# A change to a kernel

A Trainium2 kernel in raw Bass. Each change is traced through the code before it is run; then its result is given, and at the end why.

## The inputs

From the reference program:

~~~python
D_MODEL = 1024
BATCH = 1
SEQ = 256
DEPTH = 2
HEAD_DIM = 64
DIL_GROUPS = ((128, 1), (512, 4), (2048, 16))
HEADS_PER_DIL_GROUP = 4
N_HEADS_A = HEADS_PER_DIL_GROUP * len(DIL_GROUPS)
N_HEADS_B = 6
N_HEADS_C = 6
N_HEADS = N_HEADS_A + N_HEADS_B + N_HEADS_C
MIX_WIDTH = N_HEADS * HEAD_DIM
WIDTH_A = HEADS_PER_DIL_GROUP * HEAD_DIM
WIDTH_B = N_HEADS_B * HEAD_DIM
WIDTH_C = N_HEADS_C * HEAD_DIM
ROPE_DIM = HEAD_DIM // 4
ROPE_THETA = 500000.0
MOBA_BLOCK = 256
MOBA_TOPK = 3
MOBA_QCHUNK = 32
SB_QBLOCK = 128
D_FF = 4 * D_MODEL
N_BRANCHES = 3
NORM_EPS = 1e-6
IN_COLS = 3 * MIX_WIDTH + N_BRANCHES * D_MODEL
GRID_W = 64
CTX_LEN = 256
MIX_WIDTH_2 = D_MODEL
GROUP_WIDTH = MIX_WIDTH_2 // 2
N_Q_HEADS = GROUP_WIDTH // HEAD_DIM
N_KV_HEADS = N_Q_HEADS // 4
KV_WIDTH = N_KV_HEADS * HEAD_DIM
HYENA_WIDTH = GROUP_WIDTH
HYENA_ORDER = 2
HYENA_SHORT_CONV = 3
HYENA_EMB = 33
HYENA_HIDDEN = 64
HYENA_DECAY_TARGET = 1e-2
HYENA_SHORT_DECAY_PCT = 0.3
Q_BLOCK = 128
def setup_inputs(seed=0):
    out = dict(first_inputs(seed))
    for name, value in second_inputs(seed + 1).items():
        if name != "x":
            out[name + "_2"] = value
    return out
def setup_inputs(seed=0):
    import zlib
    import numpy as np
    out = dict(_drawn_inputs(seed))
    spreads = {}
    factors = {'glob_q_norm_2': 8.0,
     'glob_k_norm_2': 8.0,
     'hy_conv_b_2': 2.932,
     'win_q_norm_2': 8.0,
     'win_k_norm_2': 8.0,
     'win_sink_2': 8.0,
     'nat_q_norm_2': 8.0,
     'nat_k_norm_2': 8.0,
     'nat_rpb_2': 36.111}
    for name, (base, spread) in spreads.items():
        noise = np.random.default_rng([zlib.crc32(name.encode()), seed]).standard_normal(out[name].shape)
        drawn = base * np.exp(spread * noise) if base else spread * noise
        out[name] = jnp.asarray(drawn.astype(out[name].dtype))
    for name, factor in factors.items():
        out[name] = (out[name] * factor).astype(out[name].dtype)
    return out
~~~

## The kernel

This version passes the check below. Parts that the changes do not touch are left out, as marked.

~~~python
import math
from contextlib import ExitStack
import numpy as np
import concourse.bass as bass
from concourse import mybir
F32 = mybir.dt.float32
F32R = mybir.dt.float32r
ACT = mybir.ActivationFunctionType
ALU = mybir.AluOpType
AX_X = mybir.AxisListType.X
P = 128
SEQ = 256
D = 1024
KD = D // P
TILES = SEQ // P
DH = 64
SCALE = DH ** -0.5
EPS = 1e-6
NEG = -1e30
LAYERS = 2
# ... lines 21 to 31 left out
QH = 8
# ... lines 33 to 35 left out
HY = 512
HY_CH = 3 * HY // P
HID, EMB = 64, 33
NA_ROWS, NA_COLS, GRID_W = 8, 16, 64
ROWS = SEQ // GRID_W
# ... lines 41 to 49 left out
BANKS = 8
ANY_BANK = tuple(range(BANKS))
ATTENTION_BANKS = (0, 1, 2, 3, 4)
GATE_BANKS = (5, 6, 7)
# ... lines 54 to 116 left out
def units_of_block2(layer):
    if layer == 0:
        return [("G", 2 * p + side, t) for p in range(QH // 2) for t in range(T4) for side in range(2)]
    return [(k, 2 * p + side, t) for k in ("W", "N") for p in range(QH // 2) for t in range(TILES) for side in range(2)]
# ... lines 121 to 135 left out
class Signal:
    def __init__(self, sem, keys):
        self.sem = sem
        self.value = {k: n + 1 for n, k in enumerate(keys)}
        self.count = 0
    def at(self, *key):
        return self.sem, self.value[key]
    def by(self, *key):
        self.count += 1
        assert self.value[key] == self.count, (self.sem, key)
        return self.sem, self.count
class Steps:
    def __init__(self, eng, sem):
        self.eng, self.sem, self.n, self.last = eng, sem, 0, None
# ... lines 150 to 155 left out
    def settle(self):
        self.eng.wait_ge(*self.last)
def two_blocks(nc, A, C, out):
    ctx = ExitStack()
    with ctx:
        def sb(name, shape):
            return ctx.enter_context(nc.sbuf_tensor(name, shape, F32))
        def sem(name):
            return ctx.enter_context(nc.semaphore(name))
# ... lines 165 to 167 left out
        X = sb("X", [P, T4, D])
# ... lines 169 to 173 left out
        stat = sb("stat", [P, 4, 4, 2])
# ... lines 175 to 184 left out
        sink = sb("sink", [P, QH])
        sink_neg = sb("sink_neg", [P, QH])
# ... lines 187 to 198 left out
        rel_rows = nc.dram_tensor("rel_rows", (GRID_W, QH * REL_R, GRID_W), F32, kind="Internal").ap()
# ... lines 200 to 211 left out
        at = [0]
        S = carve(at, 2, 768)
        PT = carve(at, 2, 768)
# ... lines 215 to 224 left out
        at = [qkv_at + 2 * FF // P * SEQ]
# ... lines 226 to 245 left out
        at = [base]
# ... lines 247 to 262 left out
        PT2 = carve([4 * N4], 2, N4)
# ... lines 264 to 267 left out
        at = [base]
        Z = carve(at, T4, HY)
# ... lines 270 to 274 left out
        at = [q_at]
# ... lines 276 to 278 left out
        at = [29 * D]
# ... lines 280 to 299 left out
        at = [base + 8 * D]
# ... lines 301 to 315 left out
        at[0] = 24 * D
        wgT = carve([wq_at + 1024], 4, SEQ)
        ngT = carve([nk_at + 1024], 4, SEQ)
# ... lines 319 to 324 left out
        o3T = carve([wq_at], QH // 2, SEQ)
        y3T = carve([nk_at], QH // 2, SEQ)
        oT3r = in_acts(base + 6144, 2, 4, SEQ)
        yT3r = in_acts(base + 4096, 2, 4, SEQ)
# ... lines 329 to 333 left out
        bank_filled = [sem(f"bank_filled{b}") for b in range(BANKS)]
        bank_emptied = [sem(f"bank_emptied{b}") for b in range(BANKS)]
# ... lines 336 to 341 stand in the diff
        context_loaded = sem("context_loaded")
        ident_loaded = sem("ident_loaded")
# ... lines 344 to 366 left out
        b1u = [(l, u) for l in range(LAYERS) for u in range(len(units_of_block1()))]
        b2u = [(2 + l, u) for l in range(LAYERS) for u in range(len(units_of_block2(l)))]
        kinds = {(l, u): units_of_block1()[u][0] for l, u in b1u}
        kinds |= {(l, u): units_of_block2(l - 2)[u][0] for l, u in b2u}
        softs = [k for k in b1u + b2u if kinds[k] != "C"]
        sticks = [k for k in b1u if kinds[k] == "C"]
        ones_set = sem("ones_set")
        x_added = Signal(sem("x_added"), [("context",), (5,), (6,)])
        squares_ready = Signal(sem("squares_ready"), [(t,) for t in range(TILES)])
        gained_sum = Signal(sem("gained_sum"), [(5,)])
        rstd_ready = Signal(sem("rstd_ready"), [(n,) for n in NORMS])
# ... lines 378 to 384 stand in the diff
        heads_squared = Signal(sem("heads_squared"), HEADS_OF)
        heads_ready = Signal(sem("heads_ready"), HEADS_OF)
        cond_ready = sem("cond_ready")
        cond_ready_s = Signal(cond_ready, [("sum",), ("done",)])
        ada_ready = Signal(sem("ada_ready"), [(l,) for l in range(LAYERS)])
        sin_in_range = Signal(sem("sin_in_range"), [(0,), (1,)])
        taps_scaled = Signal(sem("taps_scaled"), [(od, d, t) for od in range(2) for d in range(2) for t in range(TILES)])
        taps_squared = Signal(sem("taps_squared"), [(0,), (1,)])
        taps_mixed = Signal(sem("taps_mixed"), [(0,), (1,)])
        spectra_ready = Signal(sem("spectra_ready"), [(0,), (1,)])
        silu_used = Signal(sem("silu_used"), [(0,)])
        pool_step = sem("pool_step")
        bias_masked = sem("bias_masked")
        spectrum_ready = Signal(sem("spectrum_ready"), [(o, s) for o in range(2) for s in range(2)])
        rsqrt_guess = Signal(sem("rsqrt_guess"), [(n,) for n in NORMS])
        probs_ready = Signal(sem("probs_ready"), [k for k in softs if kinds[k] != "G"])
        softplus_part = Signal(sem("softplus_part"), sticks)
        stick_weights = Signal(sem("stick_weights"), sticks)
        heads_guess = Signal(sem("heads_guess"), HEADS_OF)
        cond_exp = Signal(sem("cond_exp"), [(0,)])
        sin_ready = Signal(sem("sin_ready"), [(0,), (1,)])
        taps_guess = Signal(sem("taps_guess"), [(0,), (1,)])
        conv_begun = Signal(sem("conv_begun"), [(c,) for c in range(HY_CH)])
        silu_exp = Signal(sem("silu_exp"), [(l, c) for l in range(LAYERS) for c in range(8)])
        gates_of = [(l, n) for l in range(LAYERS) for n in range(6 * TILES)]
        gate_logged = Signal(sem("gate_logged"), gates_of)
# ... lines 411 to 419 stand in the diff
        uses = [0] * BANKS
        opened = [-1] * BANKS
        HALVES = half_list()
        half_at = {k: n for n, k in enumerate(HALVES)}
        loads_of = [2 if k[0] == "out" or by_features(k) else 1 for k in HALVES]
        quarters = [k + (q,) for k in HALVES if k[0] != "ada" for q in range(2)]
        quarter_at = {k: n for n, k in enumerate(quarters)}
        last_use = {}
        half_used = {}
        ended_in = {}
        logged_by = {}
        high_done = {}
        position = {}
        def bank(*key):
            return banks[number[key][0]]
        def filled(*key):
            b, n = number[key]
            return bank_filled[b], n + 1
        def emptied(*key):
            b, n = number[key]
            return bank_emptied[b], n + 1
        def x_group(name, l, t, c):
            return (name, l, c, t) if name == "wo" else (name, l, t, c)
        def down_quarter(l, k):
            return quarter_at["down", l, k // 4, k // 2 % 2, k % 2]
        def half_is_loaded(n):
# ... lines 446 to 451 stand in the diff
            width = 512 if key[0] == "in2" and key[2] == 1 else QUARTER
            return raw[:, h % SLOTS, q * width:(q + 1) * width], w_high[:, n % SPLITS, 0:width], w_low[:, n % SPLITS, 0:width]
        class Splits:
            def __init__(self, one):
                self.one, self.n = one, 0
            def due(self, *key, ahead=0):
                p = position[key] + ahead
                while self.n < len(quarters) and (self.n < SPLITS or position[self.n - SPLITS] <= p):
                    self.next()
# ... lines 461 to 465 left out
        def _(pe):
            mm, tr = nc.tensor.matmul, nc.tensor.transpose
            counts = {"used": 0, "order": 0}
            def open_bank(*key, among=ANY_BANK):
                b = min(among, key=lambda x: opened[x])
                number[key] = (b, uses[b])
                if uses[b]:
                    pe.wait_ge(bank_emptied[b], uses[b])
                uses[b] += 1
                opened[b] = max(opened) + 1
                return banks[b]
            def close_bank(ins, *key):
                ins.then_inc(filled(*key)[0], 1)
                counts["order"] += 1
# ... lines 480 to 486 stand in the diff
                if group:
                    last_use[n] = filled(*group)
# ... lines 489 to 511 left out
            def x_transposes(n, banks_of, *added):
                for group in added:
                    pe.wait_ge(*emptied(*group))
# ... lines 515 to 522 left out
            def tokens_by_features(slab, name, acts, tiles, width=512, among=ANY_BANK, ready=None, during=None):
                group = (name,) + slab[1:]
# ... lines 525 to 544 left out
            def run(steps):
                for _ in steps:
                    pass
# ... lines 548 to 589 left out
            for l in range(LAYERS):
# ... lines 591 to 662 left out
                def second(u):
                    kind, h, t = U[u]
                    if kind == "C":
                        pe.wait_ge(*stick_summed.at(l, u))
                        sp = PT[:, u % 2, 384:768]
# ... lines 668 to 740 left out
                for c in range(2):
                    for k in range(KD):
# ... lines 743 to 750 left out
                        for t in range(TILES):
                            group = ("y", l, c, t, br)
                            first, end = k == kinds_k[br][0], k == kinds_k[br][-1]
# ... lines 754 to 786 left out
                for c in range(2):
                    for t in range(TILES):
                        open_bank("down", l, t, c)
                    for k in range(FF // P):
# ... lines 791 to 801 left out
                        for t in range(TILES):
                            group = ("down", l, t, c)
# ... lines 804 to 808 left out
            def gate_rows(l, sequences):
                pe.wait_ge(*ada_ready.at(l))
                for s in range(sequences):
                    for c in range(2):
                        o = open_bank("gateB", l, s, c)
                        for k in range(4):
                            gate = ada_t[:, l, 2 * KD + 4 * c + k, s:s + 1].to_broadcast([P, P])
                            ins = mm(o[:, k * P:(k + 1) * P], gate, ident[:, :], start=True, stop=True)
# ... lines 817 to 821 left out
            def project2(l, j, tiles):
                run(tokens_by_features(("in2", l, j), "in2", layer_rows(l), tiles, width=IN2[j][1] - IN2[j][0]))
# ... lines 824 to 830 stand in the diff
                        ins = product(o[:, 0:n], (wh[:, k, :], wl[:, k, :]), (rows[:, 0, k, 0:n], rows[:, 1, k, 0:n]),
                                      k == 0, k == KD - 1)
                        if k == KD - 1:
                            close_bank(ins, *group)
                            end_quarter(key, ins, *group)
                            ended_in.setdefault((2 + l, "at"), []).append(group)
                        yield
# ... lines 838 to 844 stand in the diff
                    close_bank(ins, "heads", l, j, b)
            def turn_late_heads(j, b):
# ... lines 847 to 850 left out
            def attention2(l, filler, per_pair):
                U = units_of_block2(l)
                def scores(i):
                    u = 2 * i
                    kind, h, t = U[u]
                    first = SEQ if kind == "G" and t >= TILES else 0
                    if kind == "G":
                        if t == 0:
                            pe.wait_ge(*emptied("heads", 0, 1, h // 4))
                            pe.wait_ge(*emptied("heads", 0, 0, h // 2))
                    elif u == 0 or U[u - 1][0] != kind:
                        for j, n in {"W": ((0, 2), (1, 2)), "N": ((2, 2), (3, 4))}[kind]:
                            for b in range(n):
                                pe.wait_ge(*emptied("heads", 1, j, b))
# ... lines 865 to 881 left out
                def second(u):
                    pe.wait_ge(*probs_at(2 + l, u))
                    o = open_bank("p", 2 + l, u, 0, among=ATTENTION_BANKS)
                    for n, _ in enumerate(blocks_of(u)):
                        ins = tr(o[:, n * P:(n + 1) * P], S4[:, u % 4, n * P:(n + 1) * P], ident[:, :])
                    close_bank(ins, "p", 2 + l, u, 0)
                def values(i):
                    u = 2 * i
                    kind = U[u][0]
                    if i == 0 or U[u - 1][0] != kind:
                        for tt in range(T4):
# ... lines 893 to 899 stand in the diff
                        for side in range(2):
                            h = U[u + side][1]
                            if kind == "G":
                                v = kv2[:, b, (KVH + h // 4) * DH:(KVH + h // 4 + 1) * DH]
                            elif kind == "W":
                                v = kv3[:, b, (KVH + h // 4) * DH:(KVH + h // 4 + 1) * DH]
                            else:
# ... lines 907 to 913 stand in the diff
                    ended_in[(2 + l, "at")] = []
                    if i < PAIRS:
# ... lines 916 to 919 left out
                    if l == 1 and i in late_heads:
                        for group in late_heads[i]:
# ... lines 922 to 926 left out
            def out2(l, tiles, first, second, ready=None):
                acts = lambda k, t: tiles_of(first)(k, t) if k < 4 else tiles_of(second)(k - 4, t)
                for c in range(2):
                    run(tokens_by_features(("out2", l, c), "out2", acts, tiles, ready=None if c else ready))
            def part_of_tiles(slab, name, acts, tiles, ready=None, during=None):
                for k in range(KD):
# ... lines 933 to 939 left out
                    for t in tiles:
                        group = (name,) + slab[1:] + (t,)
# ... lines 942 to 1006 left out
            for c in range(HY_CH):
                pe.wait_ge(*emptied("in2f", 0, c))
# ... lines 1009 to 1054 left out
            pe.wait_ge(*low_ready.at("o2"))
            pe.wait_ge(*low_ready.at("y"))
# ... lines 1057 to 1064 left out
                part_of_tiles(("out2", 0, c), "out2", outs, (2, 3))
                part_of_tiles(("out2", 0, c), "out2", outs, (0, 1), during=turn_context if c else None)
# ... lines 1067 to 1074 left out
                    turn_heads(1, 0, lambda c, t: wq[:, t, c * P:(c + 1) * P], 4, TILES, 2)
            run(tokens_by_features(("in2", 1, 4), "in2", layer_rows(1), range(T4), during=turn_window_queries))
            def fill1():
# ... lines 1078 to 1085 stand in the diff
            A_ = nc.scalar.activation
            with nc.allow_non_contiguous_dma("a small vector, once"):
                act.dma_start(g_cols[:, 0, 0, :], A["norm_mix"][0].rearrange("(k p) -> p k", p=P)).then_inc(first_gain_loaded, 16)
# ... lines 1089 to 1114 left out
            def round_weights(n):
                src, high, _ = raw_quarter(n)
                if n == 0:
                    act.wait_ge(first_quarter_loaded, 16)
                else:
                    act.wait_ge(*half_is_loaded(half_at[quarters[n][:4]]))
# ... lines 1121 to 1124 left out
            def copy_out(dst, src, *key, scale=1.0):
                splits.due(*key)
                act.wait_ge(*filled(*key))
                run(A_(dst, src, ACT.Copy, scale=scale), emptied(*key))
            taken = [0]
            def take_high(ins, *key):
                taken[0] += 1
                run(ins, (high_taken, taken[0]))
                high_done[key] = (high_taken, taken[0])
# ... lines 1134 to 1143 left out
            def softmax_exp(l, u, width, src, kind, scale):
                act.wait_ge(*bias_ready.at(l, u))
# ... lines 1146 to 1152 left out
            for l in range(LAYERS):
# ... lines 1154 to 1190 left out
                def take_values(u):
                    kind, h, t = U[u]
                    first = {"A": 0, "B": 2, "C": 5}[kind] * P + h * DH
                    act.wait_ge(*filled("o", l, u))
                    if kind == "C":
                        run(A_(o_tok[:, :, first:first + DH], bank("o", l, u)[:, 0:2 * DH].rearrange("p (t n) -> p t n", t=TILES),
                               ACT.Copy), emptied("o", l, u))
                    else:
                        act.wait_ge(*sum_inverted.at(l, u))
                        run(A_(o_tok[:, t, first:first + DH], bank("o", l, u)[:, 0:DH], ACT.Copy, scale=stat[:, u % 4, 2, 1:2]),
                            emptied("o", l, u))
# ... lines 1202 to 1213 left out
                def gate_log_step():
# ... lines 1215 to 1217 left out
                    act.wait_ge(*emptied("gate", l, 9 + n // TILES, n % TILES))
# ... lines 1219 to 1307 left out
            def take_features(l, key):
                c = key[2]
                splits.due(*key)
                if l == 0 and c < HY_CH:
                    act.wait_ge(*filled(*key))
                    run(A_(uc[:, c, :], bank(*key)[:, :], ACT.Identity, scale=conv_w[:, 1, c:c + 1], bias=conv_w[:, 3, c:c + 1]),
                        conv_begun.by(c))
                else:
                    n, dst = (N4, (ag, hg)) if l == 0 else (SEQ, (wgT, ngT))
                    c -= HY_CH
                    act.wait_ge(*filled(*key))
                    run(A_(dst[c // 4][:, c % 4, :], bank(*key)[:, 0:n], ACT.Exp, scale=-1.0), silu_exp.by(l, c))
# ... lines 1320 to 1329 left out
            def attention2(l):
                U = units_of_block2(l)
                def spread_sums(i):
# ... lines 1333 to 1335 left out
                    run(A_(spread[:, :], bank("o", 2 + l, i)[:, P:2 * P], ACT.Copy), sum_spread.by(2 + l, i))
                for i in range(PAIRS + 1):
                    if i >= 2:
# ... lines 1339 to 1347 stand in the diff
                        act.wait_ge(*bias_ready.at(2 + l, u))
# ... lines 1349 to 1369 stand in the diff
            for t in (2, 3, 0, 1):
                copy_out(q2[:, t, :], bank("in2", 0, 0, t)[:, :], "in2", 0, 0, t)
            splits.due("in2", 0, 0, 1, ahead=1)
            heads_rsqrt(0, 0, T4 * QH)
            for t in range(T4):
                copy_out(kv2[:, t, :], bank("in2", 0, 1, t)[:, 0:256], "in2", 0, 1, t)
# ... lines 1376 to 1379 left out
            for j, n in ((1, KVH), (0, QH // 2)):
                for b in range(n):
                    act.wait_ge(*filled("heads", 0, j, b))
# ... lines 1383 to 1399 left out
            def take_hyena(chunks):
                for c in chunks:
                    dst = (Z, G1)[c // 4][:, :, c % 4 * P:(c % 4 + 1) * P]
# ... lines 1403 to 1409 left out
            act.wait_ge(*out_gated.at("o2"))
            act.wait_ge(*filled("nyq", 1))
            take_high(A_(oT2r[:, 0], oT2, ACT.Copy), "o2")
            for s in range(2):
                for c2 in range(2):
                    cols = slice(s * SEQ, (s + 1) * SEQ)
                    act.wait_ge(*out_gated.at("y", s, c2))
# ... lines 1417 to 1440 left out
            for t in range(TILES):
                copy_out(nq[:, t, :], bank("in2", 1, 2, t)[:, :], "in2", 1, 2, t)
# ... lines 1443 to 1446 left out
            for b in range(2):
                take_head_high(0, b)
# ... lines 1449 to 1455 stand in the diff
            run = Steps(dve, vector_step)
            V = nc.vector
            def newton(v, y, t, width=None):
# ... lines 1459 to 1462 left out
                run(V.tensor_scalar(t, t, -0.5, 1.5, ALU.mult, ALU.add))
                run.settle()
            def norm_finish(n, tiles, xn, x0=0, also=None):
# ... lines 1466 to 1472 left out
                if also is not None:
                    run(V.tensor_tensor(y, y, also, ALU.mult))
                    run.settle()
                if xn is None:
                    return
                for tt in range(tiles):
# ... lines 1479 to 1487 stand in the diff
                run(V.tensor_tensor(x[:, 1][k], value, x[:, 0][k].bitcast(F32), ALU.subtract), signal)
            def norm_evacuate(n, which, l, banks_of, due=True):
                for b in banks_of:
                    if due:
                        splits.due("hT", n, b)
                    dve.wait_ge(*high_done["hT", n, b])
# ... lines 1494 to 1522 left out
            def sequence_evacuate(n, l, s, dst, tmp, banks_of=range(4)):
                run.settle()
                for b in banks_of:
                    splits.due("hT", n, b)
                    dve.wait_ge(*high_done["hT", n, b])
# ... lines 1528 to 1554 left out
            for l in range(LAYERS):
# ... lines 1556 to 1602 left out
                def invert_sum(u):
                    if U[u][0] != "C":
                        st = stat[:, u % 4, :, :]
                        dve.wait_ge(*probs_ready.at(l, u))
                        run(V.reciprocal(st[:, 2, 1:2], st[:, 2, 0:1]), sum_inverted.by(l, u))
# ... lines 1608 to 1617 left out
                for u in range(len(U) + 1):
                    if u < len(U):
                        kind, h, t = U[u]
                        st = stat[:, u % 4, :, :]
# ... lines 1622 to 1656 left out
                    if u < len(U):
                        if kind == "C":
                            sp = PT[:, u % 2, 384:768]
# ... lines 1660 to 1670 left out
                    run(V.tensor_scalar(cond_e[:, :, :], cond_e[:, :, :], 1.0, None, ALU.add), cond_ready_s.by("sum"))
# ... lines 1672 to 1675 left out
                for b in range(4):
                    splits.due("oT", l, b)
                    dve.wait_ge(*filled("oT", l, 3))
                    dve.wait_ge(*high_done["oT", l, b])
# ... lines 1680 to 1683 left out
                def take_merged(c):
                    for b in range(2 * c, 2 * c + 2):
                        splits.due("mT", l, b)
                        dve.wait_ge(*high_done["mT", l, b])
# ... lines 1688 to 1692 left out
                for c in range(2):
                    cols = slice(c * 512, (c + 1) * 512)
                    for br in range(3):
                        for t in range(TILES):
# ... lines 1697 to 1699 left out
                            dst = merged[:, t, cols] if br == 0 else gated[:, t, :]
# ... lines 1701 to 1734 left out
                for m in range(16):
# ... lines 1736 to 1741 left out
                    dve.wait_ge(*high_done["up", l, m])
# ... lines 1743 to 1769 left out
            token_rstd, sums = nstat[:, 2, 0:TILES], nstat[:, 0, 8:8 + TILES]
# ... lines 1771 to 1773 left out
            def heads_norm(l, j, x, tiles, heads, g, rope, dup, ready, dues=()):
# ... lines 1775 to 1808 left out
                if rope:
                    hd = DH // 2
                    for t in range(TILES):
# ... lines 1812 to 1822 left out
                        run(V.tensor_tensor(x1, r[2], r[3], ALU.add))
# ... lines 1824 to 1826 left out
                if dup is not None:
                    for half in range(2):
                        ins = V.tensor_copy(dup.rearrange("p t h (a d) -> p t h a d", a=2)[:, :, :, half, :], x3)
                        run(ins, heads_ready.by(l, j) if half else None)
# ... lines 1831 to 1846 stand in the diff
                if l or c >= HY_CH:
                    return silu_finish(l, key)
                dve.wait_ge(*conv_begun.at(c))
                b = bank(*key)[:, :].rearrange("p (s n) -> p s n", s=2)
                u = uc[:, c, :].rearrange("p (s n) -> p s n", s=2)
                for s in range(2):
                    run(V.scalar_tensor_tensor(out=u[:, s, 1:SEQ], in0=b[:, s, 0:SEQ - 1], scalar=conv_w[:, 0, c:c + 1],
                                               in1=u[:, s, 1:SEQ], op0=ALU.mult, op1=ALU.add))
                run.settle()
                for s in range(2):
                    run(V.scalar_tensor_tensor(out=u[:, s, 0:SEQ - 1], in0=b[:, s, 1:SEQ], scalar=conv_w[:, 2, c:c + 1],
                                               in1=u[:, s, 0:SEQ - 1], op0=ALU.mult, op1=ALU.add), emptied(*key) if s else None)
            def take_head_low(j, b):
                key = ("heads", 1, j, b)
                dve.wait_ge(*high_done[key])
                high, low = (wqT, wkT, nqT, nkT)[j]
                if j % 2:
                    run(V.tensor_tensor(low[:, b, :], bank(*key)[:, :], high[:, b, :].bitcast(F32), ALU.subtract), emptied(*key))
                else:
# ... lines 1866 to 1873 stand in the diff
                    kind, h, t = U[u]
                    st = stat[:, u % 4, :, :]
                    n = SEQ if kind == "G" and t >= TILES else N4
                    b = bank("s", 2 + l, u)
                    dve.wait_ge(*filled("s", 2 + l, u))
                    if u >= 4:
                        dve.wait_ge(*filled("o", 2 + l, u // 2 - 2))
                        dve.wait_ge(*filled("p", 2 + l, u - 4, 0))
                    if kind == "G":
                        run(V.tensor_reduce(st[:, 0, 0:1], b[:, 0:n], AX_X, ALU.max))
                        run.settle()
                        run(V.tensor_scalar(st[:, 1, 0:1], st[:, 0, 0:1], -SCALE, None, ALU.mult), bias_ready.by(2 + l, u))
                        return
                    m = mask_w[:, t, :] if kind == "W" else rel_bias[:, t, h, :]
                    run(V.tensor_tensor_reduce(S4[:, u % 4, 0:SEQ], b[:, 0:SEQ], m, 1.0, -3e38, ALU.add, ALU.max, st[:, 0, 0:1]))
# ... lines 1889 to 1935 stand in the diff
                        key = ("out2", l, c, t)
                        splits.due(*key)
                        cols = slice(c * 512, (c + 1) * 512)
# ... lines 1939 to 1942 left out
                        run(V.tensor_tensor(X[:, t, cols], X[:, t, cols], w, ALU.add),
# ... lines 1944 to 1964 left out
            def take_heads_low(*groups):
                for j, b in groups:
                    dve.wait_ge(*high_done["heads", 0, j, b])
                    x = (qT2, kT2)[j]
                    run(V.tensor_tensor(x[:, 1, b, :], bank("heads", 0, j, b)[:, :], x[:, 0, b, :].bitcast(F32), ALU.subtract),
                        emptied("heads", 0, j, b))
# ... lines 1971 to 1980 left out
            def scale_taps(od):
                taps = all_taps[od]
                for d in range(2):
                    for t in range(TILES):
                        dve.wait_ge(*filled("tap", od, d, t))
                        first = d and t == 0
# ... lines 1987 to 2024 left out
            run(V.tensor_tensor(oT2, o2T, ag, ALU.mult), out_gated.by("o2"))
# ... lines 2026 to 2031 left out
            for od in range(2):
# ... lines 2033 to 2059 left out
                for s in range(2):
# ... lines 2061 to 2064 left out
                    else:
                        for c2 in range(2):
                            cols = slice(s * SEQ, (s + 1) * SEQ)
                            dve.wait_ge(*filled("y2", s, c2))
                            y3 = y_tmp[:, c2, :].rearrange("p (a n) -> p a n", a=2)
# ... lines 2070 to 2073 left out
                        for c2 in range(2):
                            y3 = y_tmp[:, c2, :].rearrange("p (a n) -> p a n", a=2)
                            k = slice(2 * c2, 2 * c2 + 2)
                            dve.wait_ge(*high_done["y", s, c2])
# ... lines 2078 to 2103 left out
            dve.wait_ge(bias_loaded, BIASES * 16)
            dve.wait_ge(bias_masked, 1)
            run(V.memset(no_mask, 0.0))
# ... lines 2107 to 2113 stand in the diff
        def _(pool):
            run = Steps(pool, pool_step)
            G = nc.gpsimd
            G.memset(cond[:, :, :], 0.0).then_inc(cond_zeroed, 1)
            n = QH * REL_R
            run(G.memset(rel_pad[0:n, :], 0.0))
# ... lines 2120 to 2148 left out
            with nc.allow_non_contiguous_dma("small vectors, once"):
# ... lines 2150 to 2152 left out
                for dst, src in loads:
                    pool.dma_start(dst, src).then_inc(late_loaded, 16)
            pool.wait_ge(*merged_ready.at(1, 1))
            pool.dma_start(final_g, A["norm_final"].partition_broadcast(P)).then_inc(final_g_loaded, 16)
            for dst, src in ((positions, C["positions"]), (hyena_w1, A["hy_w1_2"][0]), (hyena_w2, A["hy_w2_2"][0])):
                pool.dma_start(dst, src).then_inc(hidden_loaded, 16)
# ... lines 2159 to 2172 left out
            for r in range(ROWS):
                part = slice(r % 2 * GRID_W, (r % 2 + 1) * GRID_W)
                src = rel_rows.rearrange("c (h r) k -> c h r k", h=QH)[:, :, NA_ROWS - 1 - r:NA_ROWS - 1 - r + ROWS, :]
                pool.dma_start(rel_bias[part, r // 2, :, :], src.rearrange("c h r k -> c h (r k)")).then_inc(bias_loaded, 16)
# ... lines 2177 to 2179 left out
            for t in range(TILES):
                for h in range(QH):
# ... lines 2182 to 2187 stand in the diff
            sp.dma_start(ident[:, :], C["ident"]).then_inc(ident_loaded, 16)
            sp.dma_start(X[:, 0:TILES, 0:512], x_rows[:, :, 0:512]).then_inc(x_left_loaded, 16)
# ... lines 2190 to 2193 left out
            for n, key in enumerate(HALVES):
                name, l, c, h = key
                s = n % SLOTS
                if key == ("in", 0, 2, 0):
                    sp.dma_start(rope_a[:, :, :].rearrange("p t n -> p (t n)"), C["rope_a"]).then_inc(rope_loaded, 16)
                if key == ("in", 0, 5, 0):
                    for dst, src in masks:
                        sp.dma_start(dst, src).then_inc(masks_loaded, 16)
                if key == ("o", 0, 0, 0):
                    sp.dma_start(X[:, TILES:T4, :], A["ctx_2"][0].rearrange("(t p) n -> p t n", p=P)).then_inc(context_loaded, 16)
                if n >= SLOTS:
                    m = n - SLOTS
# ... lines 2206 to 2212 stand in the diff
                    parts = ((("w_out_a", 0, 2, 0), ("w_out_b", 0, 2, 2)), (("w_out_b", 2, 3, 0), ("w_out_c", 0, 3, 1)))[h]
                    for w, k0, k1, at_k in parts:
                        sp.dma_start(dst[:, at_k:at_k + k1 - k0, :], rows(A[w][l, k0 * P:k1 * P, cols])).then_inc(half_loaded[s], 16)
                    continue
                if name == "down":
                    at_k, cols = (2 * c + h) % 8 * 4 * P, slice(c // 4 * 512, (c // 4 + 1) * 512)
                    sp.dma_start(dst, rows(A["w_down"][l, at_k:at_k + 4 * P, cols])).then_inc(half_loaded[s], 16)
# ... lines 2220 to 2227 left out
                else:
                    dst = raw[:, s, 0:4 * (b - a)].rearrange("p (k n) -> p k n", k=4)
                    if n == 0:
                        sp.dma_start(dst[:, 0:2, :], rows(w[0:2 * P, a:b])).then_inc(first_quarter_loaded, 16)
                        sp.dma_start(X[:, 0:TILES, 512:D], x_rows[:, :, 512:D]).then_inc(x_loaded, 16)
                        sp.dma_start(dst[:, 2:4, :], rows(w[2 * P:4 * P, a:b])).then_inc(half_loaded[s], 16)
                        continue
                    sp.dma_start(dst, rows(w[4 * h * P:4 * (h + 1) * P, a:b])).then_inc(half_loaded[s], 16)
            sp.wait_ge(*x_added.at(6))
            sp.dma_start(out.rearrange("(t p) n -> p t n", p=P), X[:, 0:TILES, :]).then_inc(out_stored, 16)
            sp.wait_ge(out_stored, 16)
# ... lines 2239 to 2243 left out
def kernel(**inputs):
# ... lines 2245 to 2248 left out
    for name in INPUTS:
        arrays["in_" + name] = np.ascontiguousarray(inputs[name])
        A[name] = nc.dram_tensor("in_" + name, arrays["in_" + name].shape, F32, kind="ExternalInput").ap()
    for name, a in constants().items():
        arrays["const_" + name] = a
        C[name] = nc.dram_tensor("const_" + name, a.shape, F32, kind="ExternalInput").ap()
# ... lines 2255 to 2258 left out
~~~

## The check

Each version is built for the chip and then run in the instruction-level simulator with its race detector on. The run must end, and the outputs must be finite and agree with the reference within bounds. A version can fail by a data race, a semaphore race, a deadlock, NaN or inf, wrong values, a read of memory that it has not written, or a refusal by the build. The simulator fills memory that was never written with NaN and refuses most reads of bytes that still belong to an earlier tile. The race detector takes semaphore waits and drains, with what follows from them, as order. Queue order serves between TensorE's matmuls and transposes, except in the row-tile case below; on another engine it does not order a compute instruction's write after an earlier compute instruction's read, whatever the distance. It also counts as data races, when nothing orders them, two engines on one PSUM bank and 32-partition quadrant, reads included; two matmuls from different row tiles of one tiling mode into one bank and quadrant; and two Pool instructions in which different Q7 cores both read or both write the same 16 partitions, the cores being counted from each operand's start partition. A wait on an engine's compute instruction covers its earlier compute instructions. Most reads of SBUF or PSUM bytes last written under another tensor's name are refused, padding included.

## Change 1, to the kernel above

~~~diff
--- before.py
+++ after.py
@@ -336,6 +336,7 @@
         half_loaded = [sem(f"half_loaded{s}") for s in range(SLOTS)]
         high_ready = sem("high_ready")
         split_ready = sem("split_ready")
+        gates_split = sem("gates_split")
         quarter_used = sem("quarter_used")
         high_taken = sem("high_taken")
         x_loaded = sem("x_loaded")
@@ -378,7 +379,8 @@
         scales_ready = Signal(sem("scales_ready"), [(n,) for n in (7, 5, 8, 6)])
         qk_roped = Signal(sem("qk_roped"), [(l, j) for l in range(LAYERS) for j in range(2)])
         bias_ready = Signal(sem("bias_ready"), softs)
-        sum_inverted = Signal(sem("sum_inverted"), softs)
+        sum_inverted = Signal(sem("sum_inverted"), [k for k in softs if k in b1u])
+        pair_inverted = Signal(sem("pair_inverted"), [(l, i) for l in (2, 3) for i in range(len(units_of_block2(l - 2)) // 2)])
         sum_spread = Signal(sem("sum_spread"), [(l, i) for l in (2, 3) for i in range(len(units_of_block2(l - 2)) // 2)])
         stick_summed = Signal(sem("stick_summed"), sticks)
         merged_ready = Signal(sem("merged_ready"), [(l, c) for l in range(LAYERS) for c in range(2)])
@@ -411,9 +413,11 @@
         gates_ready = Signal(sem("gates_ready"), gates_of)
         gate_exponent = Signal(sem("gate_exponent"), gates_of)
         up_ready = Signal(sem("up_ready"), [(l, m) for l in range(LAYERS) for m in range(16)])
-        low_ready = Signal(sem("low_ready"), [("o2",), ("y",), ("o3",), ("y3",)])
-        out_gated = Signal(sem("out_gated"), [("o2",), ("y", 0, 0), ("y", 0, 1), ("y", 1, 0), ("y", 1, 1), ("o3",), ("y3",)])
-        late_heads = {0: ((2, 0), (2, 1)), 2: ((3, 0),), 3: ((3, 1),), 4: ((3, 2),), 5: ((3, 3),)}
+        low_ready = Signal(sem("low_ready"), [("o2",), ("y",), ("y3",)])
+        out_gated = Signal(sem("out_gated"), [("o2",), ("y", 0, 0), ("y", 0, 1), ("y", 1, 0), ("y", 1, 1), ("y3",)])
+        window_gated = sem("window_gated")
+        window_split = sem("window_split")
+        late_heads = {i: (group,) for i, group in enumerate(((2, 0), (2, 1), (3, 0), (3, 1), (3, 2), (3, 3)))}
         PAIRS = len(units_of_block2(0)) // 2
         assert PAIRS == len(units_of_block2(1)) // 2
         number = {}
@@ -446,6 +450,11 @@
             return half_loaded[n % SLOTS], 16 * sum(loads_of[m] for m in range(n % SLOTS, n + 1, SLOTS))
         def probs_at(l, u):
             return emptied("s", l, u) if kinds[l, u] == "G" else probs_ready.at(l, u)
+        def of_last_gates(n):
+            return quarters[n][:3] in (("in2", 1, 5), ("in2", 1, 6))
+        def split_done(n):
+            counted = sum(of_last_gates(m) == of_last_gates(n) for m in range(n + 1))
+            return gates_split if of_last_gates(n) else split_ready, counted
         def raw_quarter(n):
             key = quarters[n]
             h, q = half_at[key[:4]], key[4]
@@ -480,7 +489,7 @@
                 position[key] = counts["order"]
             def split(*key):
                 n = quarter_at[key]
-                pe.wait_ge(split_ready, n + 1)
+                pe.wait_ge(*split_done(n))
                 return w_high[:, n % SPLITS, :], w_low[:, n % SPLITS, :]
             def end_quarter(key, ins, *group):
                 n = quarter_at[key]
@@ -824,7 +833,7 @@
             def feature_groups(l, j, n):
                 for c in range(4):
                     group, key = ("in2f", l, 4 * (j - 2) + c), ("in2", l, j, c // 2, c % 2)
-                    o = open_bank(*group, among=GATE_BANKS)
+                    o = open_bank(*group, among=GATE_BANKS[:2] if l else GATE_BANKS)
                     wh, wl = (w.rearrange("p (k n) -> p k n", k=KD) for w in split(*key))
                     rows = hT3x if l else hT2
                     for k in range(KD):
@@ -838,7 +847,7 @@
             def turn_heads(l, j, src, chunks, tiles, per_bank, only=None):
                 pe.wait_ge(*heads_ready.at(l, j))
                 for b in range(chunks // per_bank) if only is None else (only,):
-                    o = open_bank("heads", l, j, b, among=ANY_BANK if only is None else GATE_BANKS)
+                    o = open_bank("heads", l, j, b, among=ANY_BANK if only is None else GATE_BANKS[2:])
                     for m in range(per_bank):
                         for t in range(tiles):
                             ins = tr(o[:, (m * tiles + t) * P:(m * tiles + t + 1) * P], src(b * per_bank + m, t), ident[:, :])
@@ -893,7 +902,7 @@
                             pe.wait_ge(*emptied("in2", l, {"G": 1, "W": 1, "N": 4}[kind], tt))
                     for side in range(2):
                         pe.wait_ge(*emptied("p", 2 + l, u + side, 0))
-                        pe.wait_ge(*sum_inverted.at(2 + l, u + side))
+                    pe.wait_ge(*pair_inverted.at(2 + l, i))
                     o = open_bank("o", 2 + l, i, among=ATTENTION_BANKS)
                     blocks = blocks_of(u)
                     for n, b in enumerate(blocks):
@@ -907,7 +916,7 @@
                                 v = nv[:, b, h * DH:(h + 1) * DH]
                             mm(o[side * DH:(side + 1) * DH, 0:P], v, PT2[:, side, n * P:(n + 1) * P], start=n == 0, stop=n == len(blocks) - 1)
                     for side in range(2):
-                        inverse = stat[:, (u + side) % 4, 2, 1:2].to_broadcast([P, DH])
+                        inverse = stat[:, (u + side) % 4, 3, 1:2].to_broadcast([P, DH])
                         ins = mm(o[side * DH:(side + 1) * DH, P:2 * P], inverse, ident[:, :], start=True, stop=True)
                     close_bank(ins, "o", 2 + l, i)
                 for i in range(PAIRS + 1):
@@ -1078,8 +1087,7 @@
                 for j in (5, 6):
                     yield from feature_groups(1, j, SEQ)
             attention2(1, fill1(), 4)
-            pe.wait_ge(*low_ready.at("o3"))
-            out2(1, range(TILES), oT3r, yT3r, lambda k: low_ready.at("o3" if k < 4 else "y3"))
+            out2(1, range(TILES), oT3r, yT3r, lambda k: low_ready.at("y3") if k >= 4 else (window_split, 1))
         @block.scalar
         def _(act):
             run = Steps(act, scalar_step)
@@ -1339,9 +1347,9 @@
                         spread_sums(i - 2)
                     for u in (2 * i - 2, 2 * i - 1) if i else ():
                         n = (2 if U[u][0] == "G" and U[u][2] >= TILES else 4) * P
-                        copy_out(PT2[:, u % 2, 0:n], bank("p", 2 + l, u, 0)[:, 0:n], "p", 2 + l, u, 0)
+                        act.wait_ge(*filled("p", 2 + l, u, 0))
+                        run(A_(PT2[:, u % 2, 0:n], bank("p", 2 + l, u, 0)[:, 0:n], ACT.Copy), emptied("p", 2 + l, u, 0))
                     for u in (2 * i, 2 * i + 1) if i < PAIRS else ():
-                        splits.due("s", 2 + l, u)
                         kind, h, t = U[u]
                         n = SEQ if kind == "G" and t >= TILES else N4
                         st = stat[:, u % 4, :, :]
@@ -1349,21 +1357,21 @@
                         if i >= 2:
                             act.wait_ge(*filled("p", 2 + l, u - 4, 0))
                         if kind == "W":
-                            run(A_(st[:, 3, 1:2], sink[:, h:h + 1], ACT.Exp, bias=st[:, 1, 0:1]))
+                            run(A_(st[:, 2, 1:2], sink[:, h:h + 1], ACT.Exp, bias=st[:, 1, 0:1]))
                         src = bank("s", 2, u)[:, 0:n] if kind == "G" else S4[:, u % 4, 0:n]
                         run(A_(S4[:, u % 4, 0:n], src, ACT.Exp, bias=st[:, 1, 0:1], scale=SCALE, accum_out=st[:, 2, 0:1]),
                             emptied("s", 2, u) if kind == "G" else probs_ready.by(2 + l, u))
-                    for key in ended_in[(2 + l, i)]:
-                        take_features(l, key)
+                    if i < PAIRS:
+                        splits.due("s", 2 + l, 2 * i + 1)
                     if l == 1 and i in late_heads:
                         for group in late_heads[i]:
                             take_head_high(*group, due=False)
-                    if l == 1 and i == 11:
-                        take_gated_high("o3", o3T, oT3r)
+                    for key in ended_in[(2 + l, i)]:
+                        take_features(l, key)
+                    if l == 1 and i == 12:
+                        act.wait_ge(window_gated, 1)
+                        take_high(A_(oT3r[:, 0], o3T, ACT.Copy), "o3")
                 spread_sums(PAIRS - 1)
-            def take_gated_high(key, x, xr):
-                act.wait_ge(*out_gated.at(key))
-                take_high(A_(xr[:, 0], x, ACT.Copy), key)
             act.wait_ge(*gained_sum.at(5))
             rsqrt_from_sums(5, TILES, 8)
             sequence_evacuate(5, 0, 0, hT2[:, :, :, 0:SEQ])
@@ -1449,7 +1457,8 @@
             for t in range(T4):
                 copy_out(nv[:, t, :], bank("in2", 1, 4, t)[:, :], "in2", 1, 4, t)
             attention2(1)
-            take_gated_high("y3", y3T, yT3r)
+            act.wait_ge(*out_gated.at("y3"))
+            take_high(A_(yT3r[:, 0], y3T, ACT.Copy), "y3")
             splits.due("out2", 1, 1, 1)
         @block.vector
         def _(dve):
@@ -1479,9 +1488,11 @@
                     run(V.tensor_scalar(xn[:, tt, 0:P], ident[:, :], nstat[:, 2, x0 + tt:x0 + tt + 1], None, ALU.mult),
                         scales_ready.by(n) if tt == tiles - 1 else None)
             def subtract_high(n):
+                if of_last_gates(n):
+                    return
                 src, high, low = raw_quarter(n)
                 dve.wait_ge(high_ready, n + 1)
-                run(V.tensor_tensor(low, src, high.bitcast(F32), ALU.subtract), (split_ready, n + 1))
+                run(V.tensor_tensor(low, src, high.bitcast(F32), ALU.subtract), split_done(n))
             splits = Splits(subtract_high)
             def take_low(x, k, value, signal, *key):
                 dve.wait_ge(*high_done[key])
@@ -1831,16 +1842,17 @@
                 else:
                     run(V.tensor_copy(small[:, 3:4], small[:, 3:4]), heads_ready.by(l, j))
                 run.settle()
-            def silu_finish(l, key):
+            def silu_finish(l, key, first=0, end=None):
                 c = key[2] - HY_CH
                 n, dst = (N4, (ag, hg)) if l == 0 else (SEQ, (wgT, ngT))
-                g = dst[c // 4][:, c % 4, :]
+                end = n if end is None else end
+                g = dst[c // 4][:, c % 4, first:end]
                 dve.wait_ge(*silu_exp.at(l, c))
                 run(V.tensor_scalar(g, g, 1.0, None, ALU.add))
                 run.settle()
                 run(V.reciprocal(g, g))
                 run.settle()
-                run(V.tensor_tensor(g, g, bank(*key)[:, 0:n], ALU.mult), emptied(*key))
+                run(V.tensor_tensor(g, g, bank(*key)[:, first:end], ALU.mult), emptied(*key) if end == n else None)
             def take_features(l, key):
                 splits.due(*key)
                 c = key[2]
@@ -1866,8 +1878,6 @@
                     k = slice(2 * b, 2 * b + 2)
                     run(V.tensor_tensor(low[:, k, :], bank(*key)[:, :].rearrange("p (a n) -> p a n", a=2), high[:, k, :].bitcast(F32),
                                         ALU.subtract), emptied(*key))
-            def gate_outputs(key, x, gate):
-                run(V.tensor_tensor(x, x, gate, ALU.mult), out_gated.by(key))
             def attention2(l):
                 U = units_of_block2(l)
                 def maximum(u):
@@ -1889,47 +1899,53 @@
                     run(V.tensor_tensor_reduce(S4[:, u % 4, SEQ:N4], b[:, SEQ:N4], no_mask, 1.0, -3e38, ALU.add, ALU.max,
                                                st[:, 0, 1:2]), emptied("s", 2 + l, u))
                     run.settle()
-                    run(V.tensor_tensor(st[:, 0, 0:1], st[:, 0, 0:1], st[:, 0, 1:2], ALU.max))
+                    run(V.tensor_reduce(st[:, 1, 1:2], st[:, 0, 0:2], AX_X, ALU.max))
                     run.settle()
                     if kind == "W":
-                        run(V.scalar_tensor_tensor(out=st[:, 1, 0:1], in0=st[:, 0, 0:1], scalar=-SCALE, in1=sink_neg[:, h:h + 1],
-                                                   op0=ALU.mult, op1=ALU.min), bias_ready.by(2 + l, u))
+                        run(V.tensor_scalar(st[:, 1, 0:1], st[:, 1, 1:2], -SCALE, sink_neg[:, h:h + 1], ALU.mult, ALU.min),
+                            bias_ready.by(2 + l, u))
                     else:
-                        run(V.tensor_scalar(st[:, 1, 0:1], st[:, 0, 0:1], -SCALE, None, ALU.mult), bias_ready.by(2 + l, u))
-                def invert_sum(u):
-                    st = stat[:, u % 4, :, :]
-                    dve.wait_ge(*probs_at(2 + l, u))
-                    if U[u][0] == "W":
-                        run(V.tensor_tensor(st[:, 2, 0:1], st[:, 2, 0:1], st[:, 3, 1:2], ALU.add))
+                        run(V.tensor_scalar(st[:, 1, 0:1], st[:, 1, 1:2], -SCALE, None, ALU.mult), bias_ready.by(2 + l, u))
+                def invert_sums(i):
+                    st = stat[:, 2 * i % 4:2 * i % 4 + 2, :, :]
+                    sums = st[:, :, 2, 0:1]
+                    for u in (2 * i, 2 * i + 1):
+                        dve.wait_ge(*probs_at(2 + l, u))
+                    if U[2 * i][0] == "W":
+                        sums = st[:, :, 3, 0:1]
+                        run(V.tensor_reduce(sums, st[:, :, 2, 0:2], AX_X, ALU.add))
                         run.settle()
-                    run(V.reciprocal(st[:, 2, 1:2], st[:, 2, 0:1]), sum_inverted.by(2 + l, u))
+                    run(V.reciprocal(st[:, :, 3, 1:2], sums), pair_inverted.by(2 + l, i))
                 def take_values(i):
                     kind, h, t = U[2 * i]
                     o = bank("o", 2 + l, i)
                     dst = {"G": o2T, "W": o3T, "N": y3T}[kind][:, h // 2, t * P:(t + 1) * P]
                     dve.wait_ge(*sum_spread.at(2 + l, i))
                     run(V.tensor_tensor(dst, o[:, 0:P], spread[:, :], ALU.mult), emptied("o", 2 + l, i))
+                def finish_gates(i):
+                    if l == 0:
+                        for key in ended_in[(2, i - 1)] if i else ():
+                            take_features(0, key)
+                        return
+                    for back, first in ((1, 0), (2, P)):
+                        for key in ended_in.get((3, i - back), ()):
+                            silu_finish(1, key, first, first + P)
                 for i in range(PAIRS + 2):
-                    if i < PAIRS:
-                        splits.due("s", 2 + l, 2 * i)
-                        maximum(2 * i)
-                        maximum(2 * i + 1)
                     if 1 <= i <= PAIRS:
-                        invert_sum(2 * i - 2)
-                        invert_sum(2 * i - 1)
-                    if i >= 2:
-                        take_values(i - 2)
-                    if i:
-                        for key in ended_in[(2 + l, i - 1)]:
-                            take_features(l, key)
+                        invert_sums(i - 1)
                     if l == 1 and i - 1 in late_heads:
                         for group in late_heads[i - 1]:
                             take_head_low(*group)
-                    if l == 1 and i == 10:
-                        run.settle()
-                        gate_outputs("o3", o3T, wgT)
-                    if l == 1 and i == 12:
-                        take_low(oT3r, slice(None), o3T, low_ready.by("o3"), "o3")
+                    if i < PAIRS:
+                        maximum(2 * i)
+                        maximum(2 * i + 1)
+                    else:
+                        finish_gates(i)
+                    if i >= 2:
+                        take_values(i - 2)
+                    if i < PAIRS:
+                        splits.due("s", 2 + l, 2 * i + 1)
+                        finish_gates(i)
             def add_gated(l, n, columns, tiles, gate_b):
                 for c in columns:
                     for t in tiles:
@@ -2107,7 +2123,7 @@
             run.settle()
             attention2(1)
             run.settle()
-            gate_outputs("y3", y3T, ngT)
+            run(V.tensor_tensor(y3T, y3T, ngT, ALU.mult), out_gated.by("y3"))
             take_low(yT3r, slice(None), y3T, low_ready.by("y3"), "y3")
             add_gated(1, 6, (0, 1), (0, 1), gate_b1)
         @block.gpsimd
@@ -2182,6 +2198,18 @@
                     b = rel_bias[:, t, h, :].rearrange("p (r c) -> p r c", r=ROWS)
                     ins = G.tensor_tensor(b, b, mask_n.unsqueeze(1).to_broadcast([P, ROWS, GRID_W]), ALU.add)
             ins.then_inc(bias_masked, 1)
+            for q, n in enumerate(filter(of_last_gates, range(len(quarters)))):
+                if q == 7:
+                    for c in range(4):
+                        pool.wait_ge(*emptied("in2f", 1, HY_CH + c))
+                    for i in range(PAIRS // 2):
+                        pool.wait_ge(*emptied("o", 3, i))
+                    G.tensor_tensor(o3T, o3T, wgT, ALU.mult).then_inc(window_gated, 1)
+                src, high, low = raw_quarter(n)
+                pool.wait_ge(high_ready, n + 1)
+                G.tensor_tensor(low, src, high.bitcast(F32), ALU.subtract).then_inc(gates_split, 1)
+            pool.wait_ge(*high_done["o3",])
+            G.tensor_tensor(oT3r[:, 1], o3T, oT3r[:, 0].bitcast(F32), ALU.subtract).then_inc(window_split, 1)
         @block.sync
         def _(sp):
             x_rows = A["x"][0].rearrange("(t p) n -> p t n", p=P)
@@ -2206,7 +2234,7 @@
                     if m in half_used:
                         sp.wait_ge(*half_used[m])
                     else:
-                        sp.wait_ge(split_ready, quarter_at[HALVES[m] + (1,)] + 1)
+                        sp.wait_ge(*split_done(quarter_at[HALVES[m] + (1,)]))
                 cols = slice(c * 512, (c + 1) * 512)
                 dst = raw[:, s, :].rearrange("p (k n) -> p k n", k=4)
                 if name == "out":
~~~

### Trace

**Step 1. Hunks in order.**
- 336: semaphore `gates_split` is added.
- 378: `sum_inverted` keeps block 1 only; `pair_inverted` is added, one key per pair.
- 411: "o3" leaves `low_ready` and `out_gated`; `window_gated` and `window_split` are added; `late_heads` becomes one group per pair, 0 to 5.
- 446, 480: `of_last_gates` and `split_done` give each quarter a semaphore and a count.
- 824, 838: layer 1 gates open banks 5 and 6; late heads open bank 7.
- 893, 907: `values` waits once per pair and reads `stat[...,3,1]`.
- 1078: `out2` takes `window_split` for k below 4.
- 1339, 1349: the scalar engine's p copies lose their `due`, the sink exponential goes to `st[:,2,1:2]`, `due` moves behind the exponentials, and "o3" rounding moves to i=12.
- 1449, 2107: y3 steps are inlined.
- 1479: the vector engine skips the last gates' quarters.
- 1831: `silu_finish` works on column ranges.
- 1866, 1889: the vector attention loop is reordered, with sums inverted in pairs.
- 2182: Pool splits eight quarters, gates o3T and makes its low part.
- 2206: SP waits through `split_done`.

**Step 2. Split counts.** The last gates have quarters ("in2",1,5 or 6,h,q), eight in all. `split_done` counts only quarters of the same class. The vector engine returns early for these eight, so its `split_ready` values stay consecutive. Pool adds one to `gates_split` for each. PE, SP and the vector engine's own `run` all use `split_done`, so `settle` waits on a reachable value. One writer per semaphore remains.

**Step 3. Can Pool's write of w_low meet an older reader or writer?** Pool waits `high_ready, n + 1`. That increment follows the rounding of the same slot, and `round_weights` must not overwrite a high slot that PE still reads; its lines 1121 to 1124 are left out. PE reads high and low of one quarter together, so order on the high slot carries over to the low slot. Raw data is ordered through the scalar engine's load wait, and SP's reload waits on Pool's second quarter of the half. All operands are SBUF with full partitions, so GPSIMD's lack of PSUM access does not bite and each Q7 core keeps its own 16 partitions.

**Step 4. Stat slots.** Pair i uses slots 2i%4 and 2i%4+1: pair 0 has 0,1; pair 1 has 2,3; pair 2 has 0,1 again.
- For W, the scalar engine writes columns (2,0) and (2,1). `tensor_reduce(sums, st[:, :, 2, 0:2], AX_X, ALU.add)` turns [P,2,2] into [P,2,1] at (3,0); `settle` follows; the reciprocal writes (3,1).
- For G and N, `sums` is (2,0), which excludes the unused (2,1).

The value matches the old sum plus sink. The maximum takes the two partial maxima at (0,0:2) after a settle, so it also matches, and `tensor_scalar` with multiply then minimum equals the former expression.

Are reuses ordered? At pair 2 `maximum` waits `filled("o", 2 + l, u // 2 - 2)`, that is o(0), whose matmul read (3,1). That matmul waited `pair_inverted`, so the reciprocal's read of (2,0) is done too. The scalar engine's new write waits `bias_ready`, which lies after this. Column (1,1), read by the bias instruction of pair 0, is ordered through `bias_ready`, the exponential and `probs_at` in `invert_sums(0)`. No write relies on the vector queue alone, which the Trainium skill says gives no read-after-write safety.

**Step 5. Pair loop, cycles.** Vector trip i is: invert(i-1), late head low(i-1), maximum(i), values(i-2), due, gates.
- i=0: maximum only, then due.
- i=1: invert(0) needs probabilities of pair 0, which the scalar engine makes from maximum(0).
- i=9: invert(8), maximum(9) needing o(7), then take_values(7) needing spread(7), which the scalar engine makes at the start of its trip 9.
- i=16: invert(15), finish_gates(16), values(14); i=17: finish_gates(17), values(15).

No wait points to a later step of the same engine.

**Step 6. Does the moved `due` starve PE?** Formerly `copy_out` could round before waiting on p. Now rounding at trip i comes after p(i-1) and both exponentials. A cycle needs PE to run filler before p(i-1) that needs a quarter rounded only in trip i. Layer 1 group g starts in trip 2g (64 yields, 4 per trip), and quarter g-2 ended in trip 2g-3, so with at least two slots trip 2g-2 already rounds it. For layer 0 the order of `scores`, `second` and the filler, `per_pair` and SPLITS are in left-out lines. The printed lines show no cycle; this stays an unproved point.

**Step 7. Banks.** Group g of the last gates ends in trip 2g+1. The first half is finished at vector trip 2g+2 and the second at 2g+3, where `end == n` (256) empties the bank. Group g+2 opens the same bank in trip 2g+4. Group 7 ends in trip 15 and is finished at 16 and 17, so range(18) suffices. The scalar exponential precedes the vector read through `silu_exp`. Late heads in bank 7: group i is emptied at vector trip i+1 before `maximum(i+1)`, so PE's next open can proceed. The last, (3,3), is emptied at trip 6, before N scores at pair 8.

**Step 8. Pool's window gate.** At q=7 Pool waits for `emptied("in2f", 1, 12..15)`, ready at vector trip 9, and `emptied("o", 3, 0..7)`, also trip 9. The scalar engine waits `window_gated` at trip 12. Before that Pool must finish q=6, whose rounding needs quarter 6-SPLITS; with two slots quarter 4 ended in trip 9, and `due` at trip 10 covers it. PE needs quarter 7 in trip 14, after the gate. No ring closes.

**Step 9. o3 data.** The gate reads o3T and wgT, both last written by the vector engine and covered by those waits. The scalar rounding waits `window_gated`. Pool's final subtract waits `high_done["o3",]`, which also follows Pool's own gate through the scalar engine, so it is more than Pool program order. The key ("o3",) matches `take_high(..., "o3")`. PE reads the high and low parts after `window_split`. The dtype of the low output is the one the vector engine wrote before.

**Step 10. End.** y3 is gated after `run.settle()`, which covers take_values(15) and the last ngT half. `out2` waits y3 for k at least 4. The scalar engine's last `due` at s(31) leaves later quarters to `due("out2", 1, 1, 1)`, which follows y3's rounding and does not depend on PE's out2.

**Step 11. Weighing.** No fault was found in the printed lines. The riskiest new access is Pool's in-place product on o3T, closed by `pool.wait_ge(*emptied("o", 3, i))` and the in2f waits. What remains is a possible hang from the later `due` in layer 0, resting on unseen lines. The forecast is that this version should pass.

Verdict before the run: it passes the check (chance of passing: 77 in 100).

### Result

The version passed the check. It also gave the right result on a Trainium2 chip.

## Why change 1 passed

A near version deadlocked:

~~~text
DeadlockException: Deadlock detected!
simulate(): machine quiescent with 11 timeline(s) still parked — deadlock:
  Core 0: ACT is stuck at I-12005 (Activation, kernel.py:1373): window_gated (Sem191) is 0 and must be >= 1. Nothing found on this core adds to it.
  Core 0: PE is stuck at I-8953 (EventSemaphore, just before kernel.py:917): bank_emptied3 (Sem111) is 101 and must be >= 102. ACT I-12010 (Activation, kernel.py:1351) would add 1, but comes 3 instructions after I-12005, where ACT is stuck; 3 more instructions would add to it.
[cut]
~~~

From that version to this one:

~~~diff
--- before.py
+++ after.py
@@ -2200,5 +2200,5 @@
             ins.then_inc(bias_masked, 1)
             for q, n in enumerate(filter(of_last_gates, range(len(quarters)))):
-                if q == 12:
+                if q == 7:
                     for c in range(4):
                         pool.wait_ge(*emptied("in2f", 1, HY_CH + c))
~~~

The product `o3T * wgT` sits inside Pool's loop over `filter(of_last_gates, range(len(quarters)))`, and only that product increments `window_gated`. The filter keeps j 5 and 6, with two halves of two quarters each: eight quarters, q from 0 to 7. `if q == 7:` is therefore true exactly once, before the last split.

At that point Pool waits for gate groups 12 to 15 and for o(0) to o(7). Both are finished in vector trip 9, ahead of the scalar engine's `act.wait_ge(window_gated, 1)` at i=12. PE first needs the eighth quarter in trip 14, so no ring closes.

The near version has `if q == 12:`, a value that q never takes. Its block is not traced, so no instruction increments the semaphore. The message says so: ACT is stuck where "window_gated (Sem191) is 0 and must be >= 1. Nothing found on this core adds to it." PE's wait on `bank_emptied3` is secondary: ACT I-12010 would increment it but comes behind I-12005, likely a p copy of the next trip.

The rule comes from the code and the message: a wait needs an increment that is actually emitted.

The trace in hindsight. The forecast was right. Steps 2 and 8 decided it: "eight in all" and the run of the block at q=7, with both waits met in vector trip 9, ACT's wait at trip 12 and PE's need in trip 14. Step 8 did not say outright that 7 is the last index; it follows from step 2. Recounted: 64 yields at 4 per trip, 16 pairs, and gate halves finished at 2g+2 and 2g+3 all hold.

No step that decides the outcome is false. One clause of step 10 is unsupported: that the last `due` "does not depend on PE's out2". `Splits.due` takes a quarter only by `position[self.n - SPLITS]`, so with the two slots that step 8 assumes, the later out2 quarters reuse slots that PE's out2 must first release. The printed order shows no ring there, because y3's rounding comes before that `due`.

Steps 3, 6, 8 and 10 rested partly on left-out lines: high-slot reuse, `per_pair` in layer 0 and the value of SPLITS, which step 8 guessed as two. The pass settles step 6's doubt of a hang from the later `due`.

To carry over. When the only increment of a semaphore moves under a condition on a loop index, count the trips to show that the condition is met, then check that its waits are satisfied before the engine that waits on it blocks.
